# A change to a kernel

A Trainium2 kernel in Tile for eight cores. Each change is traced through the code before it is run; then its result is given, and at the end why.

## The inputs

From the reference program:

~~~python
D_MODEL = 1024
BATCH = 1
SEQ = 256
DEPTH = 1
GMLP_WIDTH = D_MODEL
GMLP_GROUPS = 4
GMLP_CHUNK = 128
N_HEADS = 8
HEAD_DIM = D_MODEL // N_HEADS
ATTN_WIDTH = N_HEADS * HEAD_DIM
MOBA_BLOCK = 256
MOBA_TOPK = 3
MOBA_QCHUNK = 16
N_EXPERTS = 32
TOP_K = 4
D_EXPERT = D_MODEL
SWIGLU_LIMIT = 7.0
SWIGLU_ALPHA = 1.702
MOE_BLOCK = 256
LN_EPS = 1e-5
DEEPNORM_ALPHA = (2 * DEPTH) ** 0.25
DEEPNORM_BETA = (8 * DEPTH) ** -0.25
IN_SPLITS = (GMLP_WIDTH, GMLP_WIDTH, ATTN_WIDTH, ATTN_WIDTH, ATTN_WIDTH, D_MODEL, D_MODEL)
IN_COLS = sum(IN_SPLITS)
kernel_name = "hybrid_gmlp_moba_moe_deepnorm"
_drawn_inputs = setup_float32
def setup_float32(seed: int = 0) -> dict:
    key = jax.random.key(0)
    ks = jax.random.split(key, 24)
    f32 = jnp.float32
    def nrm(k, shape, scale):
        return jax.random.normal(k, shape, f32) * scale
    D, L, E, F = D_MODEL, DEPTH, N_EXPERTS, D_EXPERT
    C, G = GMLP_CHUNK, GMLP_GROUPS
    return {
        "x": nrm(ks[0], (BATCH, SEQ, D), 1.0),
        "ln_in_g": 1.0 + nrm(ks[1], (D,), 0.02),
        "ln_in_b": nrm(ks[2], (D,), 0.02),
        "w_in": nrm(ks[3], (L, D, IN_COLS), D ** -0.5),
        "gmlp_ln_g": 1.0 + nrm(ks[4], (L, GMLP_WIDTH), 0.02),
        "gmlp_ln_b": nrm(ks[5], (L, GMLP_WIDTH), 0.02),
        "w_spatial": nrm(ks[6], (L, G, C, C), C ** -0.5),
        "b_spatial": 1.0 + nrm(ks[7], (L, G, C), 0.02),
        "w_branch_a": nrm(ks[8], (L, GMLP_WIDTH, D), GMLP_WIDTH ** -0.5),
        "w_branch_b": nrm(ks[9], (L, ATTN_WIDTH, D), ATTN_WIDTH ** -0.5),
        "w_out": nrm(ks[10], (L, D, D), DEEPNORM_BETA * D ** -0.5),
        "ln_mix_g": 1.0 + nrm(ks[11], (L, D), 0.02),
        "ln_mix_b": nrm(ks[12], (L, D), 0.02),
        "w_router": nrm(ks[13], (L, D, E), D ** -0.5),
        "b_router": nrm(ks[14], (L, E), 0.01),
        "w_up": nrm(ks[15], (L, E, D, 2 * F), D ** -0.5),
        "b_up": nrm(ks[16], (L, E, 2 * F), 0.01),
        "w_down": nrm(ks[17], (L, E, F, D), DEEPNORM_BETA * F ** -0.5),
        "b_down": nrm(ks[18], (L, E, D), 0.01),
        "ln_ffn_g": 1.0 + nrm(ks[19], (L, D), 0.02),
        "ln_ffn_b": nrm(ks[20], (L, D), 0.02),
    }
def setup_float32(seed=0):
    import zlib
    import numpy as np
    out = dict(_drawn_inputs(seed))
    spreads = {}
    factors = {'gmlp_ln_g': 74.075,
     'gmlp_ln_b': 79.767,
     'b_spatial': 58.538,
     'b_router': 3.477,
     'b_up': 8.0,
     'b_down': 8.0,
     'ln_ffn_g': 23.04,
     'ln_ffn_b': 23.807}
    for name, (base, spread) in spreads.items():
        noise = np.random.default_rng([zlib.crc32(name.encode()), seed]).standard_normal(out[name].shape)
        drawn = base * np.exp(spread * noise) if base else spread * noise
        out[name] = __import__('jax').numpy.asarray(drawn.astype(out[name].dtype))
    for name, factor in factors.items():
        out[name] = (out[name] * factor).astype(out[name].dtype)
    return out
def setup_inputs():
    return {k: jnp.asarray(v).astype(jnp.bfloat16) for k, v in setup_float32(0).items()}
~~~

## The kernel

This version passes the check below.

~~~python
from concourse import mybir
import concourse.bass as bass
C8 = ("core_a", "core_b", "hbm")
C4 = ("core_a", "core_b")
GROUPS = [list(range(8))]
BF = mybir.dt.bfloat16
FH = mybir.dt.float16
F32 = mybir.dt.float32
I32 = mybir.dt.int32
ALU = mybir.AluOpType
ACTF = mybir.ActivationFunctionType
ET = mybir.EngineType
AX = mybir.AxisListType
EPS = 1e-5
ALPHA = 2.0 ** 0.25
YS = 1.0 / 64.0
DEPTH = 4
NWARM = 13
def input_shard_spec():
    return {
        "gmlp_ln_g": (None, C8),
        "gmlp_ln_b": (None, C8),
        "w_spatial": (None, C4, None, None),
        "b_spatial": (None, C4, None),
        "w_branch_a": (None, None, C8),
        "w_branch_b": (None, None, C8),
        "w_out": (None, C8, None),
        "w_up": (None, C8, None, None),
        "b_up": (None, C8, None),
        "w_down": (None, C8, None, None),
        "b_down": (None, C8, None),
    }
def kernel(tc, ins, outs):
    nc = tc.nc
    v, s, g, pe, sy = nc.vector, nc.scalar, nc.gpsimd, nc.tensor, nc.sync
    with (
        tc.sbuf_pool(name="wts", bufs=1) as wp,
        tc.sbuf_pool(name="keep", bufs=1) as kp,
        tc.sbuf_pool(name="work", bufs=2) as rp,
        tc.psum_pool(name="ps", bufs=1) as pp,
    ):
        _body(tc, nc, v, s, g, pe, sy, wp, kp, rp, pp, ins, outs)
def _body(tc, nc, v, s, g, pe, sy, wp, kp, rp, pp, ins, outs):
    KB = 1024
    def PA():
        return pp.tile([128, 512], F32, name="pa", tag="A", bufs=4)
    def PB(dt=F32):
        return pp.tile([128, 2048 // mybir.dt.size(dt)], dt, name="pb", tag="B", bufs=4)
    def K(shape, dt, name):
        return kp.tile(shape, dt, name=name)
    def nbytes(shape, dt):
        n = mybir.dt.size(dt)
        for d in shape[1:]:
            n *= d
        return (n + 31) // 32 * 32
    off = [144 * KB]
    off2 = [144 * KB]
    def EA(shape, dt, name):
        off[0] -= nbytes(shape, dt)
        assert off[0] >= 96 * KB, off[0]
        return wp.tile(shape, dt, name=name, offset=off[0])
    def EB(shape, dt, name):
        off2[0] -= nbytes(shape, dt)
        assert off2[0] >= 124 * KB, off2[0]
        return wp.tile(shape, dt, name=name, offset=off2[0])
    pid = nc.partition_id(engines=[ET.SP, ET.Pool])
    xt = [EA([128, 1024], BF, f"x{t}") for t in range(2)]
    xh = [EA([128, 1024], FH, f"xh{t}") for t in range(2)]
    x = ins["x"][0]
    for t in range(2):
        sy.dma_start(out=xt[t][:], in_=x[t * 128:(t + 1) * 128, :])
    rows = EA([81, 128], BF, "rows")
    NT = 7
    win = [EA([128, 8, 128], BF, f"win{i}") for i in range(NT)]
    wb = EA([128, 8, 128], BF, "wb")
    xo = EA([128, 256], BF, "xo")
    def xo_load(t):
        sy.dma_start(
            out=xo[t * 64:(t + 1) * 64, :],
            in_=x[bass.ds(pid * 16 + t * 128, 16), :].rearrange("p (q c) -> q p c", q=4),
        )
    s.dma_start(out=rows[0:8, :], in_=ins["ln_in_g"][:].rearrange("(k c) -> k c", c=128))
    s.dma_start(out=rows[8:16, :], in_=ins["ln_in_b"][:].rearrange("(k c) -> k c", c=128))
    s.dma_start(out=rows[16:80, :], in_=ins["b_up"][0].rearrange("e (j c) -> (e j) c", c=128))
    s.dma_start(out=rows[80:81, :], in_=ins["gmlp_ln_g"][:, :])
    wsp = EA([128, 128], BF, "wsp")
    crow = EA([1, 256], BF, "crow")
    grow = EA([4, 6, 256], BF, "grow")
    wr = EA([128, 8, 32], BF, "wr")
    br = EA([1, 32], BF, "br")
    bd = K([4, 1024], BF, "bd")
    wa = EA([128, 8, 128], BF, "wa")
    wo = EA([128, 1024], BF, "wo")
    s.dma_start(out=wb[:], in_=ins["w_branch_b"][0].rearrange("(p k) c -> p k c", k=8))
    s.dma_start(out=wr[:], in_=ins["w_router"][0].rearrange("(k p) e -> p k e", p=128))
    def grow_load(en, i):
        k = ("ln_in_g", "ln_in_b", "ln_mix_g", "ln_mix_b", "ln_ffn_g", "ln_ffn_b")[i]
        a = ins[k][:] if len(ins[k].shape) == 1 else ins[k][0]
        en.dma_start(out=grow[:, i, :], in_=a.rearrange("(q c) -> q c", q=4))
    wv = ins["w_in"][0].rearrange("(k p) (s c) -> p k s c", p=128, s=NT)
    for n, i in enumerate((1, 0, 2, 3, 4, 5, 6)):
        sy.dma_start(out=win[i][:], in_=wv[:, :, i, bass.ds(pid * 128, 128)])
        if n == 1:
            sy.dma_start(out=wsp[:], in_=ins["w_spatial"][0, 0])
        if n in (1, 2):
            xo_load(n - 1)
        if n in (4, 5):
            grow_load(sy, n)
    sy.dma_start(out=wa[:], in_=ins["w_branch_a"][0].rearrange("(p k) c -> p k c", k=8))
    sy.dma_start(out=wo[:], in_=ins["w_out"][0])
    ident = K([128, 128], FH, "ident")
    v.memset(ident[:], 0.0)
    g.affine_select(out=ident[:], in_=ident[:], compare_op=ALU.not_equal, fill=1.0, base=0, pattern=[[-1, 128]], channel_multiplier=1)
    identb = K([128, 128], BF, "identb")
    v.tensor_copy(out=identb[:], in_=ident[:])
    mhalf = K([128, 2], F32, "mhalf")
    v.memset(mhalf[:], -0.5)
    junk = K([128, 1], F32, "junk")
    v.memset(junk[:], 0.0)
    s.activation(out=junk[:], in_=junk[:], func=ACTF.Gelu)
    mneg = K([128, 128], BF, "mneg")
    v.memset(mneg[:], 0.0)
    g.affine_select(out=mneg[:], in_=mneg[:], compare_op=ALU.is_ge, fill=1e30, base=0, pattern=[[-1, 128]], channel_multiplier=1)
    g.dma_start(out=crow[0:1, 0:128], in_=ins["gmlp_ln_b"][:, :])
    g.dma_start(out=crow[0:1, 128:256], in_=ins["b_spatial"][0])
    for i in range(4):
        grow_load(g, i)
    g.dma_start(out=br[:], in_=ins["b_router"][:, :])
    g.dma_start(out=bd[:], in_=ins["b_down"][0])
    wz = wp.tile([128, 512], BF, name="wz", offset=0)
    v.memset(wz[:], 0.0)
    pw = PA()
    for _ in range(NWARM):
        pe.matmul(pw[:], lhsT=wz[:, 0:128], rhs=wz[:], start=True, stop=True)
    stream = []
    Wg, Wu, Wd = {}, {}, {}
    def pace():
        n = len(stream)
        if n > DEPTH:
            tc.add_manual_dep(
                stream[-1].ins,
                stream[n - 1 - DEPTH].ins.name,
                mybir.DependencyInfo(mybir.DependencyClass.Sync, mybir.DependencyReason.DATA),
                reason="pace",
            )
    def load_expert(e):
        base = (e % 3) * 48 * KB
        up = ins["w_up"][0, e].rearrange("(k p) (h c n) -> p k h c n", p=128, h=2, c=4)
        fine = e < 2
        for c in range(4):
            for h, W in ((0, Wg), (1, Wu)):
                t = wp.tile([128, 8, 256], BF, name=f"w{h}{e}_{c}", offset=base + (2 * c + h) * 4 * KB)
                W[e, c] = t
                for k in ((0, 4), (4, 8)) if fine else ((0, 8),):
                    stream.append(sy.dma_start(out=t[:, k[0]:k[1], :], in_=up[:, k[0]:k[1], h, c, :]))
                    pace()
        if e == 3:
            for hh in range(2):
                for i in range(2):
                    t = wp.tile([128, 4, 512], BF, name=f"wd{e}_{hh}{i}", offset=base + (32 + (2 * hh + i) * 4) * KB)
                    src = ins["w_down"][0, e, i * 512:(i + 1) * 512, hh * 512:(hh + 1) * 512].rearrange("(j p) n -> p j n", p=128)
                    for j in range(4):
                        Wd[e, 4 * i + j, hh] = t[:, j, :]
                    for j in ((0, 2), (2, 4)) if hh and i else ((0, 4),):
                        stream.append(sy.dma_start(out=t[:, j[0]:j[1], :], in_=src[:, j[0]:j[1], :]))
                        pace()
            return
        for i in range(4):
            t = wp.tile([128, 2, 1024], BF, name=f"wd{e}_{i}", offset=base + (32 + i * 4) * KB)
            for j in range(2):
                for hh in range(2):
                    Wd[e, 2 * i + j, hh] = t[:, j, hh * 512:(hh + 1) * 512]
            for j in ((0, 1), (1, 2)) if fine else ((0, 2),):
                stream.append(
                    sy.dma_start(
                        out=t[:, j[0]:j[1], :],
                        in_=ins["w_down"][0, e, i * 256 + j[0] * 128:i * 256 + j[1] * 128, :].rearrange("(j p) n -> p j n", p=128),
                    )
                )
                pace()
    st_m = K([128, 2, 2], F32, "st_m")
    st_r = K([128, 8, 4], F32, "st_r")
    ya_m = K([128, 256], FH, "ya_m")
    yb_m = K([128, 256], FH, "yb_m")
    ya_r = EA([128, 8, 256], FH, "ya_r")
    yb_r = EA([128, 8, 256], FH, "yb_r")
    p_m = EB([128, 2, 1024], FH, "p_m")
    p_r = K([128, 2, 1024], FH, "p_r")
    h_m = K([128, 256], BF, "h_m")
    h_r = K([128, 2, 1024], BF, "h_r")
    G_m = K([32, 32], F32, "G_m")
    G_r = K([128, 2, 4], F32, "G_r")
    f_r = p_r
    o_m = K([128, 256], BF, "o_m")
    o_r = h_r
    shared = [st_r, ya_r, yb_r, p_r, h_r, G_r]
    with tc.collective(replica_groups=GROUPS, shared_outs=[t[:] for t in shared], sems=14) as cc:
        sems = list(cc.sems)
        def xchg(dst, src, i, src_ap=None, **kw):
            inc = cc.remote_dma_broadcast_einops(
                dst[:], src[:] if src_ap is None else src_ap, remote_sem=sems[i], **kw)
            cc.wait_inc(sems[i], inc, acquire=[dst[:]])
        cols = K([128, 81], F32, "cols")
        ptr = PB(BF)
        pe.transpose(ptr[:, 0:81], rows[:], identb[0:81, 0:81])
        v.tensor_copy(out=cols[:], in_=ptr[:, 0:81])
        for _ in range(4):
            pe.matmul(pw[:], lhsT=wz[:, 0:128], rhs=wz[:], start=True, stop=True)
        hT = EA([128, 8, 2, 128], FH, "hT")
        for t in range(2):
            bs = rp.tile([128, 2, 6], F32, name="bs")
            for i in range(2):
                v.bn_stats(out=bs[:, i, :], in_=xt[t][:, i * 512:(i + 1) * 512])
            mv = rp.tile([128, 2], F32, name="mv")
            v.bn_aggr(out=mv[:], in_=bs[:])
            rs = rp.tile([128, 1], F32, name="rs")
            v.tensor_scalar(out=rs[:], in0=mv[:, 1:2], scalar1=EPS, scalar2=None, op0=ALU.add)
            g.tensor_tensor(out=rs[:], in0=rs[:], in1=mhalf[:, 0:1], op=ALU.pow)
            v.tensor_scalar(out=xh[t][:], in0=xt[t][:], scalar1=mv[:, 0:1], scalar2=rs[:], op0=ALU.subtract, op1=ALU.mult)
        pk = [PB(FH) for _ in range(2)]
        for t in range(2):
            for k in range(8):
                o = pk[k // 4][:].rearrange("p (k t n) -> p k t n", k=4, t=2)[:, k % 4, t, :]
                pe.transpose(o, xh[t][:, k * 128:(k + 1) * 128], ident[:])
        for k in range(8):
            o = hT[:, k].rearrange("p t n -> p (t n)")
            i = pk[k // 4][:].rearrange("p (k n) -> p k n", k=4)[:, k % 4, :]
            if k < 4:
                v.tensor_scalar(out=o, in0=i, scalar1=cols[:, k:k + 1], scalar2=cols[:, 8 + k:9 + k], op0=ALU.mult, op1=ALU.add)
            else:
                s.activation(out=o, in_=i, func=ACTF.Identity, bias=cols[:, 8 + k:9 + k], scale=cols[:, k:k + 1])
        def projT(i):
            p = PA()
            for k in range(8):
                pe.matmul(p[:, 0:256], lhsT=win[i][:, k, :], rhs=hT[:, k].rearrange("p t n -> p (t n)"), start=(k == 0), stop=(k == 7))
            return p
        def projN(i):
            p = PA()
            for t in range(2):
                for k in range(8):
                    pe.matmul(p[:, t * 128:(t + 1) * 128], lhsT=hT[:, k, t, :], rhs=win[i][:, k, :], start=(k == 0), stop=(k == 7))
            return p
        va = EA([128, 2, 128], F32, "va")
        p = projN(1)
        s.activation(out=va[:].rearrange("p t c -> p (t c)"), in_=p[:, 0:256], func=ACTF.Gelu)
        for t in range(2):
            bs = rp.tile([128, 6], F32, name="bs1")
            v.bn_stats(out=bs[:], in_=va[:, t, :])
            v.bn_aggr(out=st_m[:, t, :], in_=bs[:])
            v.scalar_tensor_tensor(out=st_m[:, t, 1:2], in0=st_m[:, t, 0:1], scalar=st_m[:, t, 0:1], in1=st_m[:, t, 1:2], op0=ALU.mult, op1=ALU.add)
        v.tensor_scalar(out=st_m[:, :, 1:2], in0=st_m[:, :, 1:2], scalar1=EPS, scalar2=None, op0=ALU.add)
        xchg(st_r, st_m, 0, src_ap=st_m[:].rearrange("p t m -> p (t m)"), repeat="R p f -> S p R f")
        uT = K([128, 256], F32, "uT")
        p = projT(0)
        s.activation(out=uT[:], in_=p[:, 0:256], func=ACTF.Gelu)
        qT = EA([128, 256], FH, "qT")
        p = projT(2)
        v.tensor_scalar(out=qT[:], in0=p[:, 0:256], scalar1=-(128.0 ** -0.5), scalar2=None, op0=ALU.mult)
        kT = EA([128, 256], FH, "kT")
        p = projT(3)
        s.copy(out=kT[:], in_=p[:, 0:256])
        vt = EA([128, 2, 128], FH, "vt")
        p = projN(4)
        v.tensor_copy(out=vt[:].rearrange("p t c -> p (t c)"), in_=p[:, 0:256])
        sc = []
        for t in range(2):
            p = PB()
            pe.matmul(p[:, 0:128 * (t + 1)], lhsT=qT[:, t * 128:(t + 1) * 128], rhs=kT[:, 0:128 * (t + 1)], start=True, stop=False)
            pe.matmul(p[:, t * 128:t * 128 + 128], lhsT=identb[:], rhs=mneg[:], start=False, stop=True)
            sc.append(p)
        ex = EB([128, 2, 256], FH, "ex")
        D = EB([128, 2, 128], FH, "D")
        for t in range(2):
            n = 128 * (t + 1)
            mn = rp.tile([128, 1], F32, name="mn")
            v.tensor_reduce(out=mn[:], in_=sc[t][:, 0:n], axis=AX.X, op=ALU.min)
            sm = rp.tile([128, 1], F32, name="sm")
            s.activation(out=ex[:, t, 0:n], in_=sc[t][:, 0:n], func=ACTF.Exp, bias=mn[:], scale=-1.0, accum_out=sm[:])
            v.reciprocal(out=sm[:], in_=sm[:])
            v.tensor_scalar(out=D[:, t, :], in0=ident[:], scalar1=sm[:], scalar2=None, op0=ALU.mult)
        PT0 = EB([128, 256], FH, "PT0")
        PT1 = EB([128, 128], FH, "PT1")
        p = PB()
        pe.matmul(p[:, 0:128], lhsT=ex[:, 0, 0:128], rhs=D[:, 0, :], start=True, stop=True)
        pe.matmul(p[:, 128:256], lhsT=ex[:, 1, 0:128], rhs=D[:, 1, :], start=True, stop=True)
        pe.matmul(p[:, 256:384], lhsT=ex[:, 1, 128:256], rhs=D[:, 1, :], start=True, stop=True)
        v.tensor_copy(out=PT0[:], in_=p[:, 0:256])
        v.tensor_copy(out=PT1[:], in_=p[:, 256:384])
        p = PB()
        pe.matmul(p[:, 0:256], lhsT=vt[:, 0, :], rhs=PT0[:], start=True, stop=False)
        pe.matmul(p[:, 128:256], lhsT=vt[:, 1, :], rhs=PT1[:], start=False, stop=True)
        v.tensor_copy(out=yb_m[:], in_=p[:, 0:256])
        xchg(yb_r, yb_m, 2, repeat="R (c k) f -> S (R c) k f", sizes={"k": 8})
        gts = []
        for i, scl in ((5, 0.5), (6, 0.5 * YS)):
            p = projT(i)
            th = EB([128, 256], F32, f"th{i}")
            s.activation(out=th[:], in_=p[:, 0:256], func=ACTF.Tanh, scale=0.5)
            v.tensor_scalar(out=th[:], in0=th[:], scalar1=1.0, scalar2=scl, op0=ALU.add, op1=ALU.mult)
            gts.append(th)
        g.affine_select(out=wsp[:], in_=wsp[:], compare_op=ALU.is_ge, fill=0.0, base=0, pattern=[[-1, 128]], channel_multiplier=1)
        p = PB(BF)
        pe.transpose(p[:, 0:128], wsp[:], identb[:])
        wT = EB([128, 128], BF, "wT")
        v.tensor_copy(out=wT[:], in_=p[:, 0:128])
        onec = K([128, 1], BF, "onec")
        v.memset(onec[:], 1.0)
        p = PB()
        pe.matmul(p[0:1, 0:128], lhsT=onec[:], rhs=wT[:], start=True, stop=True)
        rsum = K([1, 128], F32, "rsum")
        s.copy(out=rsum[:], in_=p[0:1, 0:128])
        crf = K([1, 256], F32, "crf")
        v.tensor_copy(out=crf[:], in_=crow[:])
        onef = K([1, 128], F32, "onef")
        v.memset(onef[:], 1.0)
        p = PB()
        pe.matmul(p[:, 0:128], lhsT=crf[0:1, 0:128], rhs=rsum[:], start=True, stop=False)
        pe.matmul(p[:, 0:128], lhsT=onef[:], rhs=crf[0:1, 128:256], start=False, stop=True)
        Rb = EB([128, 2, 128], F32, "Rb")
        for t in range(2):
            s.copy(out=Rb[:, t, :], in_=p[:, 0:128])
        mall = K([128, 2, 2], F32, "mall")
        v.tensor_reduce(out=mall[:].rearrange("p t m -> p (t m)"), in_=st_r[:].rearrange("p r f -> p f r"), axis=AX.X, op=ALU.add)
        v.tensor_scalar(out=mall[:], in0=mall[:], scalar1=0.125, scalar2=None, op0=ALU.mult)
        v2 = K([128, 2], F32, "v2")
        v.tensor_tensor(out=v2[:], in0=mall[:, :, 0], in1=mall[:, :, 0], op=ALU.mult)
        v.tensor_tensor(out=v2[:], in0=v2[:], in1=mall[:, :, 1], op=ALU.subtract)
        v.tensor_scalar(out=v2[:], in0=v2[:], scalar1=-1.0, scalar2=EPS, op0=ALU.mult, op1=ALU.max)
        g.tensor_tensor(out=v2[:], in0=v2[:], in1=mhalf[:], op=ALU.pow)
        vn = EB([128, 2, 128], FH, "vn")
        p = PB()
        for t in range(2):
            v.tensor_scalar(out=vn[:, t, :], in0=va[:, t, :], scalar1=mall[:, t, 0:1], scalar2=v2[:, t:t + 1], op0=ALU.subtract, op1=ALU.mult)
            pe.matmul(p[:, t * 128:(t + 1) * 128], lhsT=vn[:, t, :], rhs=wT[:], start=True, stop=True)
        vs = EB([128, 256], F32, "vs")
        v.scalar_tensor_tensor(out=vs[:], in0=p[:, 0:256], scalar=cols[:, 80:81], in1=Rb[:].rearrange("p t c -> p (t c)"), op0=ALU.mult, op1=ALU.add)
        v.scalar_tensor_tensor(out=ya_m[:], in0=vs[:], scalar=YS, in1=uT[:], op0=ALU.mult, op1=ALU.mult)
        xchg(ya_r, ya_m, 1, repeat="R (c k) f -> S (R c) k f", sizes={"k": 8})
        identf = K([128, 128], F32, "identf")
        v.tensor_copy(out=identf[:], in_=ident[:])
        b0 = K([128, 32], FH, "b0")
        b1 = K([128, 32], FH, "b1")
        v.memset(b0[:], 0.0)
        v.memset(b1[:], 0.0)
        b0f = K([128, 16], F32, "b0f")
        v.tensor_reduce(out=b0f[:], in_=identf[:].rearrange("p (r q) -> p q r", r=8), axis=AX.X, op=ALU.add)
        v.tensor_copy(out=b0[:, 0:16], in_=b0f[:])
        v.tensor_copy(out=b1[:, 16:32], in_=b0[:, 0:16])
        bq = K([128, 2, 4, 16], F32, "bq")
        for t in range(2):
            v.tensor_reduce(
                out=bq[:, t, 0, :], in_=identf[:, t * 64:(t + 1) * 64].rearrange("k (q p) -> k p q", q=4),
                axis=AX.X, op=ALU.add)
        v.tensor_scalar(out=bq[:, :, 0, :], in0=bq[:, :, 0, :], scalar1=0.25, scalar2=None, op0=ALU.mult)
        for q in range(1, 4):
            v.tensor_copy(out=bq[:, :, q, :], in_=bq[:, :, 0, :])
        bsel = K([4, 128], BF, "bsel")
        v.memset(bsel[:], 1.0)
        bs4 = bsel[:].rearrange("k (t q p) -> k t q p", t=2, q=4)
        g.affine_select(out=bs4, in_=bs4, compare_op=ALU.is_equal, fill=0.0, base=0, pattern=[[0, 2], [1, 4], [0, 16]], channel_multiplier=-1)
        epsr = K([1, 2], F32, "epsr")
        v.memset(epsr[:, 0:1], 0.0)
        v.memset(epsr[:, 1:2], EPS)
        gains = K([128, 6, 256], BF, "gains")
        for i in range(3):
            p = PB()
            pe.matmul(p[:], lhsT=bsel[:], rhs=grow[:, 2 * i:2 * i + 2, :].rearrange("q i c -> q (i c)"), start=True, stop=True)
            s.copy(out=gains[:, 2 * i:2 * i + 2, :].rearrange("q i c -> q (i c)"), in_=p[:])
        bqs = K([128, 128], F32, "bqs")
        v.tensor_scalar(out=bqs[:], in0=bq[:].rearrange("k t q p -> k (t q p)"), scalar1=1.0 / 256.0, scalar2=None, op0=ALU.mult)
        def ln_own(src, sq, gi, out, square=True):
            if square:
                xs = rp.tile([128, 256], FH, name="xs", bufs=1)
                v.scalar_tensor_tensor(out=xs[:], in0=src, scalar=1.0, in1=src, op0=ALU.mult, op1=ALU.mult, accum_out=sq[:, 1:2])
            p = PB()
            pe.matmul(p[:, 0:2], lhsT=onef[:], rhs=epsr[:], start=True, stop=False)
            pe.matmul(p[:, 0:2], lhsT=bqs[:], rhs=sq[:], start=False, stop=True)
            m2 = rp.tile([128, 1], F32, name="m2")
            v.tensor_scalar(out=m2[:], in0=p[:, 0:1], scalar1=p[:, 0:1], scalar2=-1.0, op0=ALU.mult, op1=ALU.mult)
            rs = rp.tile([128, 1], F32, name="rso")
            v.tensor_scalar(out=rs[:], in0=m2[:], scalar1=p[:, 1:2], scalar2=EPS, op0=ALU.add, op1=ALU.max)
            g.tensor_tensor(out=rs[:], in0=rs[:], in1=mhalf[:, 0:1], op=ALU.pow)
            xn = rp.tile([128, 256], F32, name="xn", bufs=1)
            v.scalar_tensor_tensor(out=xn[:], in0=src, scalar=p[:, 0:1], in1=gains[:, 2 * gi, :], op0=ALU.subtract, op1=ALU.mult)
            v.scalar_tensor_tensor(out=out, in0=xn[:], scalar=rs[:], in1=gains[:, 2 * gi + 1, :], op0=ALU.mult, op1=ALU.add)
        sq0 = K([128, 2], F32, "sq0")
        v.tensor_reduce(out=sq0[:, 0:1], in_=xo[:], axis=AX.X, op=ALU.add)
        h0 = K([128, 256], F32, "h0")
        ln_own(xo[:], sq0, 0, h0[:])
        v.tensor_scalar(out=h0[:], in0=h0[:], scalar1=ALPHA, scalar2=None, op0=ALU.mult)
        wrf = EB([128, 8, 32], F32, "wrf")
        v.tensor_copy(out=wrf[:], in_=wr[:])
        brf = K([1, 32], F32, "brf")
        v.tensor_copy(out=brf[:], in_=br[:])
        pb_ = PA()
        for k in range(8):
            pe.matmul(pb_[:, 0:256], lhsT=wb[:, k, :], rhs=yb_r[:, k, :], start=(k == 0), stop=(k == 7))
        mb = EB([128, 256], F32, "mb")
        v.tensor_tensor(out=mb[:], in0=pb_[:, 0:256], in1=gts[1][:], op=ALU.mult)
        pa_ = PA()
        for k in range(8):
            pe.matmul(pa_[:, 0:256], lhsT=wa[:, k, :], rhs=ya_r[:, k, :], start=(k == 0), stop=(k == 7))
        ma = EB([128, 256], F32, "ma")
        mT = EB([128, 256], FH, "mT")
        v.tensor_tensor(out=ma[:], in0=pa_[:, 0:256], in1=gts[0][:], op=ALU.mult)
        v.tensor_tensor(out=mT[:], in0=ma[:], in1=mb[:], op=ALU.add)
        for t in range(2):
            for hh in range(2):
                p = PA()
                pe.matmul(p[:], lhsT=mT[:, t * 128:(t + 1) * 128], rhs=wo[:, hh * 512:(hh + 1) * 512], start=True, stop=True)
                o = p_m[:, t, hh * 512:(hh + 1) * 512]
                if hh == 0:
                    v.tensor_copy(out=o, in_=p[:])
                else:
                    s.copy(out=o, in_=p[:])
        xchg(p_r, p_m, 3, rearrange="R (S p) t n -> S (R p) t n")
        def fold(src, parts=((0, 0), (0, 1), (1, 0), (1, 1)), p=None, first=True):
            p = PB() if p is None else p
            for t, a in parts:
                j = t * 2 + a
                for h_, bm in ((0, b0), (1, b1)):
                    q = 2 * a + h_
                    pe.matmul(
                        p[32 * j:32 * j + 32, 0:256], lhsT=bm[:], rhs=src[:, t, q * 256:(q + 1) * 256],
                        start=(first and h_ == 0), stop=(h_ == 1), skip_group_check=not first)
            return p
        p = fold(p_r)
        h1 = K([128, 256], F32, "h1")
        sq1 = K([128, 2], F32, "sq1")
        v.scalar_tensor_tensor(out=h1[:], in0=p[:, 0:256], scalar=1.0 / YS, in1=h0[:], op0=ALU.mult, op1=ALU.add, accum_out=sq1[:, 0:1])
        h2 = K([128, 256], F32, "h2")
        ln_own(h1[:], sq1, 1, h2[:])
        s.copy(out=h_m[:], in_=h2[:])
        inc = cc.remote_dma_broadcast_einops(
            h_r[:], h_m[:], remote_sem=sems[4], repeat="R (t q p) c -> S (R p) t (q c)", sizes={"t": 2, "q": 4})
        cc.wait_inc(sems[4], inc, acquire=[h_r[:]])
        p = PB()
        for i in range(2):
            pe.transpose(p[:, i * 128:(i + 1) * 128], h2[:, i * 128:(i + 1) * 128], identf[:])
        h2T = EB([128, 2, 4, 32], F32, "h2T")
        for i in range(2):
            (v.tensor_copy if i == 0 else s.copy)(
                out=h2T[:, i].rearrange("c q (t p) -> c t q p", t=2),
                in_=p[:, i * 128:(i + 1) * 128].rearrange("c (t q p) -> c t q p", t=2, q=4),
            )
        p = PB()
        for i in range(2):
            for q in range(4):
                pe.matmul(p[0:32, 0:32], lhsT=h2T[:, i, q, :], rhs=wrf[:, q * 2 + i, :], start=(q == 0 and i == 0), stop=False)
        pe.matmul(p[0:32, 0:32], lhsT=onef[0:1, 0:32], rhs=brf[:], start=False, stop=True)
        pw2 = PA()
        for _ in range(7):
            pe.matmul(pw2[:], lhsT=identb[:], rhs=h_r[:, 0, 0:512], start=True, stop=True)
        lg = K([32, 32], F32, "lg")
        v.tensor_copy(out=lg[:], in_=p[0:32, 0:32])
        t8 = K([32, 8], F32, "t8")
        v.max(out=t8[:], in_=lg[:])
        nm = K([32, 1], F32, "nm")
        v.tensor_scalar(out=nm[:], in0=t8[:, 0:1], scalar1=-1.0, scalar2=None, op0=ALU.mult)
        eg = K([32, 32], F32, "eg")
        s.activation(out=eg[:], in_=lg[:], func=ACTF.Exp, bias=nm[:])
        gsum = K([32, 1], F32, "gsum")
        v.scalar_tensor_tensor(out=eg[:], in0=lg[:], scalar=t8[:, 3:4], in1=eg[:], op0=ALU.is_ge, op1=ALU.mult, accum_out=gsum[:])
        v.reciprocal(out=gsum[:], in_=gsum[:])
        v.tensor_scalar(out=G_m[:], in0=eg[:], scalar1=gsum[:], scalar2=None, op0=ALU.mult)
        inc = cc.remote_dma_broadcast_einops(
            G_r[:], G_m[:], remote_sem=sems[5], rearrange="R (t p) (S e) -> S (R p) t e", sizes={"t": 2, "S": 8})
        cc.wait_inc(sems[5], inc, acquire=[G_r[:]])
        s.activation(out=junk[0:32, :], in_=eg[:, 0:1], func=ACTF.Silu)
        v.tensor_scalar(out=h2[:], in0=h2[:], scalar1=ALPHA, scalar2=None, op0=ALU.mult)
        for e in range(4):
            load_expert(e)
        uinc = K([128, 128], FH, "uinc")
        v.memset(uinc[:], 1.0)
        g.affine_select(out=uinc[:], in_=uinc[:], compare_op=ALU.is_ge, fill=0.0, base=0, pattern=[[1, 128]], channel_multiplier=-1)
        ones = K([128, 128], FH, "ones")
        v.memset(ones[:], 1.0)
        iota1 = K([128, 384], FH, "iota1")
        for o_ in (0, 64):
            g.iota(iota1[:, o_:384 if o_ else 64], pattern=[[1, 320 if o_ else 64]], base=1, channel_multiplier=0, allow_small_or_imprecise_dtypes=True)
        colu = K([128, 4, 8], F32, "colu")
        v.tensor_scalar(
            out=colu[:], in0=cols[:, 16:80].rearrange("p (e j) -> p e j", e=4)[:, :, 8:16],
            scalar1=7.0, scalar2=None, op0=ALU.add,
        )
        XeT = [K([128, 8, 256], BF, f"XeT{i}") for i in range(2)]
        ST = K([128, 2, 3, 256], FH, "ST")
        Dg = K([128, 2, 2, 128], FH, "Dg")
        A = K([128, 8, 320], FH, "actT")
        v.memset(A[:, :, 256:320], 0.0)
        ye0 = K([128, 512], BF, "ye0")
        ye = K([128, 2, 1024], BF, "ye")
        GG = [K([128, 2, 256], FH, f"gg{i}") for i in range(2)]
        RL = [K([128, 2, 256], FH, f"rl{i}") for i in range(2)]
        SG = [K([128, 2, 256], FH, f"sg{i}") for i in range(2)]
        for t_ in SG + RL:
            v.memset(t_[:], 0.0)
        m = K([128, 2, 4], FH, "m")
        v.tensor_scalar(out=m[:], in0=G_r[:], scalar1=0.0, scalar2=None, op0=ALU.is_gt)
        ppos = PB()
        pe.matmul(ppos[:, 0:8], lhsT=uinc[:], rhs=m[:].rearrange("p t e -> p (t e)"), start=True, stop=False)
        pe.matmul(ppos[:, 4:8], lhsT=ones[:], rhs=m[:, 0, :], start=False, stop=True)
        pcnt = PB()
        for t in range(2):
            pe.matmul(pcnt[0:1, 0:4], lhsT=ones[:, 0:1], rhs=m[:, t, :], start=(t == 0), stop=(t == 1))
        ci = K([1, 12], I32, "ci")
        cf = K([1, 8], F32, "cf")
        v.tensor_scalar(out=ci[:, 0:4], in0=pcnt[0:1, 0:4], scalar1=32.0, scalar2=None, op0=ALU.max)
        for b in range(2):
            v.tensor_scalar(out=cf[:, 4 * b:4 * b + 4], in0=pcnt[0:1, 0:4], scalar1=64.5 + 128 * b, scalar2=511.0, op0=ALU.is_gt, op1=ALU.mult)
        v.tensor_scalar(out=ci[:, 4:12], in0=cf[:], scalar1=1.0, scalar2=None, op0=ALU.add)
        pos = K([128, 2, 4], F32, "pos")
        v.tensor_tensor(out=pos[:].rearrange("p t e -> p (t e)"), in0=ppos[:, 0:8], in1=m[:].rearrange("p t e -> p (t e)"), op=ALU.mult)
        G16 = K([128, 2, 4], FH, "G16")
        Gs = K([128, 2, 4], F32, "Gs")
        S = K([128, 4, 2, 384], BF, "S")
        def build_S(e):
            for t in range(2):
                v.tensor_scalar(out=S[:, e, t, :], in0=iota1[:], scalar1=pos[:, t, e:e + 1], scalar2=None, op0=ALU.is_equal)
        with tc.manual_schedule(engines={ET.PE, ET.Activation, ET.DVE, ET.Pool}):
            R1 = {}
            ENG = (("pe", pe, ET.PE), ("s", s, ET.Activation), ("v", v, ET.DVE))
            _, vals = nc.values_load_multi_w_load_instructions(
                ci[0:1, :], engines=[x_[2] for x_ in ENG], min_val=1, max_val=512,
                skip_runtime_bounds_check_because="the counts are clamped to 32..256 tokens and the widths are 1 or 512 by construction")
            def regs(e):
                for nm_, en, _et in ENG:
                    n = vals[e]
                    R1[nm_, "n", e] = en.shape_register(e)
                    en.move_shape([R1[nm_, "n", e]], [[(1, n)]])
                    if nm_ != "pe":
                        R1[nm_, "x", e] = en.shape_register(8 + e)
                        en.move_shape([R1[nm_, "x", e]], [[(1, n), (256, 2)]])
            def regs2(e):
                for b in (1, 2):
                    for nm_, en, _et in ENG:
                        R1[nm_, b, e] = en.shape_register(16 + 2 * e + b - 1)
                        en.move_shape([R1[nm_, b, e]], [[(1, vals[4 * b + e])]])
            def dyn(ap, who, kind, e):
                return ap.shape_from_register(R1[who, kind, e])
            def gather(e):
                for kk in range(4):
                    p = PB()
                    for k2 in range(2):
                        k = kk * 2 + k2
                        for t in range(2):
                            pe.matmul(
                                dyn(p[:, k2 * 256:(k2 + 1) * 256], "pe", "n", e), lhsT=h_r[:, t, k * 128:(k + 1) * 128],
                                rhs=dyn(S[:, e, t, 64:320], "pe", "n", e), start=(t == 0), stop=(t == 1))
                    o = XeT[e % 2][:, 2 * kk:2 * kk + 2, :]
                    i = p[:].rearrange("p (k n) -> p k n", k=2)
                    if kk % 2 == 0:
                        v.tensor_copy(out=dyn(o, "v", "x", e), in_=dyn(i, "v", "x", e))
                    else:
                        s.activation(out=dyn(o, "s", "x", e), in_=dyn(i, "s", "x", e), func=ACTF.Copy)
            def diag(e):
                for t in range(2):
                    v.tensor_scalar(out=Dg[:, e % 2, t, :], in0=ident[:], scalar1=Gs[:, t, e:e + 1], scalar2=None, op0=ALU.mult)
            def slots(e):
                p, q = PB(), PB()
                for t in range(2):
                    cs = slice(t * 128, (t + 1) * 128)
                    for o, lt in (
                        (p[:, cs], S[:, e, t, 0:128]),
                        (q[:, cs], S[:, e, t, 128:256]),
                        (q[:, 256 + t * 128:256 + (t + 1) * 128], S[:, e, t, 256:384]),
                    ):
                        pe.matmul(o, lhsT=lt, rhs=Dg[:, e % 2, t, :], start=True, stop=True)
                v.tensor_copy(out=ST[:, e % 2, 0, :], in_=p[:, 0:256])
                s.copy(out=ST[:, e % 2, 1:3, :].rearrange("p b n -> p (b n)"), in_=q[:])
            def fill(p, n):
                for _ in range(n):
                    pe.matmul(p[:], lhsT=identb[:], rhs=h_r[:, 0, 0:512], start=True, stop=True, skip_group_check=True)
            def up(e):
                pend = None
                def finish(c):
                    i = c % 2
                    v.tensor_scalar(out=dyn(RL[i][:], "v", "x", e), in0=dyn(RL[i][:], "v", "x", e), scalar1=14.0, scalar2=-6.0, op0=ALU.min, op1=ALU.add)
                    v.tensor_tensor(out=A[:, 2 * c:2 * c + 2, 0:256], in0=SG[i][:], in1=RL[i][:], op=ALU.mult)
                for c in range(4):
                    i = c % 2
                    pgu = []
                    for W in (Wg, Wu):
                        p = PB()
                        if e == 3 and c:
                            fill(p, 3)
                        for jj in range(2):
                            for k in range(8):
                                pe.matmul(
                                    dyn(p[:, jj * 256:(jj + 1) * 256], "pe", "n", e),
                                    lhsT=W[e, c][:, k, jj * 128:(jj + 1) * 128],
                                    rhs=dyn(XeT[e % 2][:, k, :], "pe", "n", e), start=(k == 0), stop=(k == 7))
                        pgu.append(p)
                    for jj in range(2):
                        j = 2 * c + jj
                        v.tensor_scalar(
                            out=dyn(GG[i][:, jj, :], "v", "n", e), in0=dyn(pgu[0][:, jj * 256:(jj + 1) * 256], "v", "n", e),
                            scalar1=cols[:, 16 + e * 16 + j:17 + e * 16 + j], scalar2=7.0, op0=ALU.add, op1=ALU.min)
                    for jj in range(2):
                        j = 2 * c + jj
                        s.activation(
                            out=dyn(RL[i][:, jj, :], "s", "n", e), in_=dyn(pgu[1][:, jj * 256:(jj + 1) * 256], "s", "n", e),
                            func=ACTF.Relu, bias=colu[:, e, j:j + 1])
                    s.activation(out=dyn(SG[i][:], "s", "x", e), in_=dyn(GG[i][:], "s", "x", e), func=ACTF.Silu, scale=1.702)
                    if c == 0 and e < 3:
                        regs(e + 1)
                        regs2(e + 1)
                    if c == 2:
                        if e < 3:
                            gather(e + 1)
                        else:
                            combine(e - 1)
                            slots(e)
                    if pend is not None:
                        finish(pend)
                    pend = c
                finish(pend)
            def more(e, p, b, j, hh):
                pe.matmul(
                    dyn(p[:], "pe", b, e), lhsT=A[:, j, 128 * b - 64:128 * b + 64],
                    rhs=dyn(Wd[e, j, hh], "pe", b, e), start=(j == 0), stop=(j == 7))
            def down(e):
                for b, hh in ((1, 0), (1, 1), (2, 0), (2, 1)):
                    p = PB()
                    for j in range(8):
                        more(e, p, b, j, hh)
                    o, i = ye[:, b - 1, hh * 512:(hh + 1) * 512], p[:]
                    if hh == 0:
                        v.tensor_copy(out=dyn(o, "v", b, e), in_=dyn(i, "v", b, e))
                    else:
                        s.activation(out=dyn(o, "s", b, e), in_=dyn(i, "s", b, e), func=ACTF.Copy)
                p0 = PB()
                for j in range(8):
                    for hh in range(2):
                        pe.matmul(p0[64 * hh:64 * hh + 64, :], lhsT=A[:, j, 0:64], rhs=Wd[e, j, hh], start=(j == 0), stop=(j == 7))
                v.tensor_copy(out=ye0[:], in_=p0[:])
            f_m = [[wp.tile([128, 512], FH, name=f"f_m{t}{hh}", offset=(48 + 2 * t + hh) * KB) for hh in range(2)] for t in range(2)]
            def send_half(hh):
                for t in range(2):
                    if t:
                        s.copy(out=f_m[t][hh][:], in_=Y[t][hh][:])
                    else:
                        v.tensor_copy(out=f_m[t][hh][:], in_=Y[t][hh][:])
                for t in (1, 0):
                    o = f_r[:, t, hh * 512:(hh + 1) * 512]
                    inc = cc.remote_dma_broadcast_einops(
                        o, f_m[t][hh][:], remote_sem=sems[6 + 2 * t + hh], rearrange="R (S p) n -> S (R p) n")
                    cc.wait_inc(sems[6 + 2 * t + hh], inc, acquire=[o])
            yz = wp.tile([128, 2, 512], BF, name="yz", offset=52 * KB)
            def down_half(hh):
                e = 3
                p0 = [PB() for _ in range(2)]
                q = [PB() for _ in range(2)]
                for js in ((0, 1, 2, 3), (4, 5), (6, 7)) if hh else ((0, 1, 2, 3), (4, 5, 6, 7)):
                    for j in js:
                        for b in (1, 2):
                            more(e, q[b - 1], b, j, hh)
                    for j in js:
                        for n in range(2):
                            pe.matmul(
                                p0[n][64 * n:64 * n + 64, 0:256], lhsT=A[:, j, 0:64],
                                rhs=Wd[e, j, hh][:, n * 256:(n + 1) * 256], start=(j == 0), stop=(j == 7))
                s.copy(out=yz[0:64, hh, 0:256], in_=p0[0][0:64, 0:256])
                v.tensor_copy(out=yz[64:128, hh, 256:512], in_=p0[1][64:128, 0:256])
                for b in (1, 2):
                    v.tensor_copy(
                        out=dyn(ye[:, b - 1, hh * 512:(hh + 1) * 512], "v", b, e), in_=dyn(q[b - 1][:], "v", b, e))
                for t in range(2):
                    pe.matmul(
                        Y[t][hh][:], lhsT=ST[:, e % 2, 0, t * 128:(t + 1) * 128], rhs=yz[:, hh, :],
                        start=False, stop=False, skip_group_check=True)
                for t in range(2):
                    rest(e, t, hh)
                send_half(hh)
            def rest(e, t, hh):
                for b in (1, 2):
                    pe.matmul(
                        dyn(Y[t][hh][:], "pe", b, e), lhsT=ST[:, e % 2, b, t * 128:(t + 1) * 128],
                        rhs=dyn(ye[:, b - 1, hh * 512:(hh + 1) * 512], "pe", b, e),
                        start=False, stop=(e == 3 and b == 2), skip_group_check=True)
            def combine(e):
                for t in range(2):
                    for hh in range(2):
                        pe.matmul(
                            Y[t][hh][:], lhsT=ST[64 * hh:64 * hh + 64, e % 2, 0, t * 128:(t + 1) * 128],
                            rhs=ye0[64 * hh:64 * hh + 64, :], start=False, stop=False, skip_group_check=True)
                    for hh in range(2):
                        rest(e, t, hh)
            regs(0)
            build_S(0)
            gather(0)
            v.tensor_copy(out=G16[:], in_=G_r[:])
            v.tensor_scalar(out=Gs[:], in0=G_r[:], scalar1=1.0 / 1.702, scalar2=None, op0=ALU.mult)
            for e in range(1, 4):
                build_S(e)
            regs2(0)
            p = PB(FH)
            for t in range(2):
                pe.transpose(p[0:4, t * 128:(t + 1) * 128], G16[:, t, :], ident[:])
            GT = K([4, 256], FH, "GT")
            s.copy(out=GT[:], in_=p[0:4, 0:256])
            diag(0)
            slots(0)
            Y = [[PA() for _ in range(2)] for _ in range(2)]
            for e in range(4):
                up(e)
                if e == 0:
                    for t in range(2):
                        for hh in range(2):
                            pe.matmul(Y[t][hh][:], lhsT=GT[:, t * 128:(t + 1) * 128], rhs=bd[:, hh * 512:(hh + 1) * 512], start=True, stop=False, skip_group_check=True)
                if 0 < e < 3:
                    combine(e - 1)
                if 0 < e < 3:
                    slots(e)
                if e < 3:
                    diag(e + 1)
                    down(e)
                if e == 2:
                    v.memset(yz[:], 0.0)
            for hh in range(2):
                down_half(hh)
            pf = [PB() for _ in range(2)]
            for p in pf:
                pe.matmul(p[:, 0:256], lhsT=identf[:], rhs=h2[:], start=True, stop=False, skip_group_check=True)
        sq2 = K([128, 2], F32, "sq2")
        for hh in range(2):
            for t in (1, 0):
                for p in pf:
                    fold(f_r, ((t, hh),), p, False)
        xs = rp.tile([128, 256], FH, name="xs", bufs=1)
        s.activation(out=xs[:], in_=pf[1][:, 0:256], func=ACTF.Square, accum_out=sq2[:, 1:2])
        v.tensor_reduce(out=sq2[:, 0:1], in_=pf[0][:, 0:256], axis=AX.X, op=ALU.add)
        ln_own(pf[0][:, 0:256], sq2, 2, o_m[:], False)
        for t in range(2):
            for hh in range(2):
                o = o_r[:, t, hh * 512:(hh + 1) * 512]
                j = t * 64 + hh * 32
                inc = cc.remote_dma_broadcast_einops(
                    o, o_m[j:j + 32, :], remote_sem=sems[10 + 2 * t + hh],
                    repeat="R (q p) c -> S (R p) (q c)", sizes={"q": 2})
                cc.wait_inc(sems[10 + 2 * t + hh], inc, acquire=[o])
    for t in range(2):
        for hh in range(2):
            cs = slice(hh * 512, (hh + 1) * 512)
            sy.dma_start(out=outs[0][0, t * 128:(t + 1) * 128, cs], in_=o_r[:, t, cs])
~~~

## The check

Each version is built for the chip and then run in the instruction-level simulator with its race detector on. The run must end, and the outputs must be finite and agree with the reference within bounds. A version can fail by a data race, a semaphore race, a deadlock, NaN or inf, wrong values, a read of memory that it has not written, or a refusal by the build. The simulator fills memory that was never written with NaN and refuses most reads of bytes that still belong to an earlier tile. Tile gives a tile its slot at its first write; tiles of one tag take their slots in the order in which the code first writes them, while other ready work may be reordered; a deadlock over slots is found when the kernel is built. The race detector takes semaphore waits and drains, with what follows from them, as order. Queue order serves between TensorE's matmuls and transposes, except in the row-tile case below; on another engine it does not order a compute instruction's write after an earlier compute instruction's read, whatever the distance. It also counts as data races, when nothing orders them, two engines on one PSUM bank and 32-partition quadrant, reads included; two matmuls from different row tiles of one tiling mode into one bank and quadrant; and two Pool instructions in which different Q7 cores both read or both write the same 16 partitions, the cores being counted from each operand's start partition. A wait on an engine's compute instruction covers its earlier compute instructions. Most reads of SBUF or PSUM bytes last written under another tensor's name are refused, padding included.

## Change 1, to the kernel above

~~~diff
--- before.py
+++ after.py
@@ -368,10 +368,9 @@
             s.copy(out=gains[:, 2 * i:2 * i + 2, :].rearrange("q i c -> q (i c)"), in_=p[:])
         bqs = K([128, 128], F32, "bqs")
         v.tensor_scalar(out=bqs[:], in0=bq[:].rearrange("k t q p -> k (t q p)"), scalar1=1.0 / 256.0, scalar2=None, op0=ALU.mult)
-        def ln_own(src, sq, gi, out, square=True):
-            if square:
-                xs = rp.tile([128, 256], FH, name="xs", bufs=1)
-                v.scalar_tensor_tensor(out=xs[:], in0=src, scalar=1.0, in1=src, op0=ALU.mult, op1=ALU.mult, accum_out=sq[:, 1:2])
+        def ln_own(src, sq, gi, out):
+            xs = rp.tile([128, 256], FH, name="xs", bufs=1)
+            v.scalar_tensor_tensor(out=xs[:], in0=src, scalar=1.0, in1=src, op0=ALU.mult, op1=ALU.mult, accum_out=sq[:, 1:2])
             p = PB()
             pe.matmul(p[:, 0:2], lhsT=onef[:], rhs=epsr[:], start=True, stop=False)
             pe.matmul(p[:, 0:2], lhsT=bqs[:], rhs=sq[:], start=False, stop=True)
@@ -414,15 +413,13 @@
                 else:
                     s.copy(out=o, in_=p[:])
         xchg(p_r, p_m, 3, rearrange="R (S p) t n -> S (R p) t n")
-        def fold(src, parts=((0, 0), (0, 1), (1, 0), (1, 1)), p=None, first=True):
+        def fold(src, parts=((0, 0), (0, 1), (1, 0), (1, 1)), p=None):
             p = PB() if p is None else p
             for t, a in parts:
                 j = t * 2 + a
                 for h_, bm in ((0, b0), (1, b1)):
                     q = 2 * a + h_
-                    pe.matmul(
-                        p[32 * j:32 * j + 32, 0:256], lhsT=bm[:], rhs=src[:, t, q * 256:(q + 1) * 256],
-                        start=(first and h_ == 0), stop=(h_ == 1), skip_group_check=not first)
+                    pe.matmul(p[32 * j:32 * j + 32, 0:256], lhsT=bm[:], rhs=src[:, t, q * 256:(q + 1) * 256], start=(h_ == 0), stop=(h_ == 1))
             return p
         p = fold(p_r)
         h1 = K([128, 256], F32, "h1")
@@ -570,7 +567,7 @@
                 s.copy(out=ST[:, e % 2, 1:3, :].rearrange("p b n -> p (b n)"), in_=q[:])
             def fill(p, n):
                 for _ in range(n):
-                    pe.matmul(p[:], lhsT=identb[:], rhs=h_r[:, 0, 0:512], start=True, stop=True, skip_group_check=True)
+                    pe.matmul(p[:], lhsT=identb[:], rhs=S[:, 0].rearrange("p t n -> p (t n)")[:, 0:512], start=True, stop=True, skip_group_check=True)
             def up(e):
                 pend = None
                 def finish(c):
@@ -646,32 +643,31 @@
                     inc = cc.remote_dma_broadcast_einops(
                         o, f_m[t][hh][:], remote_sem=sems[6 + 2 * t + hh], rearrange="R (S p) n -> S (R p) n")
                     cc.wait_inc(sems[6 + 2 * t + hh], inc, acquire=[o])
-            yz = wp.tile([128, 2, 512], BF, name="yz", offset=52 * KB)
-            def down_half(hh):
+            def down_half(hh, F):
                 e = 3
-                p0 = [PB() for _ in range(2)]
+                p0 = PB()
                 q = [PB() for _ in range(2)]
                 for js in ((0, 1, 2, 3), (4, 5), (6, 7)) if hh else ((0, 1, 2, 3), (4, 5, 6, 7)):
                     for j in js:
                         for b in (1, 2):
                             more(e, q[b - 1], b, j, hh)
                     for j in js:
-                        for n in range(2):
-                            pe.matmul(
-                                p0[n][64 * n:64 * n + 64, 0:256], lhsT=A[:, j, 0:64],
-                                rhs=Wd[e, j, hh][:, n * 256:(n + 1) * 256], start=(j == 0), stop=(j == 7))
-                s.copy(out=yz[0:64, hh, 0:256], in_=p0[0][0:64, 0:256])
-                v.tensor_copy(out=yz[64:128, hh, 256:512], in_=p0[1][64:128, 0:256])
+                        n = j % 2
+                        pe.matmul(
+                            p0[64 * n:64 * n + 64, :], lhsT=A[:, j, 0:64],
+                            rhs=Wd[e, j, hh], start=(j < 2), stop=(j >= 6))
+                    fill(F, 2 if js[0] == 0 else 1)
+                s.copy(out=ye0[:], in_=p0[:])
                 for b in (1, 2):
                     v.tensor_copy(
                         out=dyn(ye[:, b - 1, hh * 512:(hh + 1) * 512], "v", b, e), in_=dyn(q[b - 1][:], "v", b, e))
                 for t in range(2):
                     pe.matmul(
-                        Y[t][hh][:], lhsT=ST[:, e % 2, 0, t * 128:(t + 1) * 128], rhs=yz[:, hh, :],
+                        Y[t][hh][:], lhsT=ST[:, e % 2, 0, t * 128:(t + 1) * 128], rhs=ye0[:],
                         start=False, stop=False, skip_group_check=True)
-                for t in range(2):
                     rest(e, t, hh)
                 send_half(hh)
+                fill(F, 4 if hh else 1)
             def rest(e, t, hh):
                 for b in (1, 2):
                     pe.matmul(
@@ -715,22 +711,16 @@
                 if e < 3:
                     diag(e + 1)
                     down(e)
-                if e == 2:
-                    v.memset(yz[:], 0.0)
+            F = PB()
             for hh in range(2):
-                down_half(hh)
-            pf = [PB() for _ in range(2)]
-            for p in pf:
-                pe.matmul(p[:, 0:256], lhsT=identf[:], rhs=h2[:], start=True, stop=False, skip_group_check=True)
+                down_half(hh, F)
         sq2 = K([128, 2], F32, "sq2")
+        pf = PB()
         for hh in range(2):
             for t in (1, 0):
-                for p in pf:
-                    fold(f_r, ((t, hh),), p, False)
-        xs = rp.tile([128, 256], FH, name="xs", bufs=1)
-        s.activation(out=xs[:], in_=pf[1][:, 0:256], func=ACTF.Square, accum_out=sq2[:, 1:2])
-        v.tensor_reduce(out=sq2[:, 0:1], in_=pf[0][:, 0:256], axis=AX.X, op=ALU.add)
-        ln_own(pf[0][:, 0:256], sq2, 2, o_m[:], False)
+                fold(f_r, ((t, hh),), pf)
+        v.scalar_tensor_tensor(out=h1[:], in0=pf[:, 0:256], scalar=1.0, in1=h2[:], op0=ALU.mult, op1=ALU.add, accum_out=sq2[:, 0:1])
+        ln_own(h1[:], sq2, 2, o_m[:])
         for t in range(2):
             for hh in range(2):
                 o = o_r[:, t, hh * 512:(hh + 1) * 512]
~~~

### Trace

1. Hunks, in the diff's order.
 a. `ln_own` loses `square`; `xs` and the square sum into `sq[:, 1:2]` are now always made.
 b. `fold` loses `first`; each call now starts its own group at `h_ == 0`, output quadrant `32*j`.
 c. `fill` reads `S[:, 0]` flattened, columns 0:512, in place of `h_r[:, 0, 0:512]`.
 d. `yz` (2 KiB at 52 KB) goes. `down_half` takes `F`; one bank `p0` with j split by parity; ACT copies it to `ye0`; the Y matmul reads `ye0`; `rest` moves into the same t loop; fills are added.
 e. The memset of `yz` and the two `pf` seed matmuls go; `F = PB()` is added.
 f. The tail uses one `pf`, allocated after the manual schedule; DVE forms `h1 = pf + h2`, with a sum into `sq2[:, 0:1]`, then `ln_own(h1[:], ...)`.

2. Hunk a, callers. The calls are `ln_own(xo[:], sq0, 0, h0[:])`, `ln_own(h1[:], sq1, 1, h2[:])` and the last one. None passes a fifth argument. `xs` has one slot in `rp` and is written three times, all on DVE; its tile is never read afterwards. The generated dependencies cover the reuse.

3. Hunk b, fold for `p_r`. Four parts give j = 0,1,2,3, starts 0, 32, 64, 96. In each, `b0` has start, `b1` has stop: the same flags as before with `first=True`. This call is unchanged.

4. Fold for `f_r`. First trip hh=0, t=1: j=2, partitions 64:96, q=0 start, q=1 stop. Then t=0: j=0. Then hh=1: j=3, j=1. Does a start clear another part's bits? By the Trainium skill's PSUM page, on trn2 a start clears the bank only on the 32-partition quadrants written, and each part owns one quadrant, so no open group loses bits. All four quadrants of columns 0:256 are written before the read of `pf[:, 0:256]`. All contractions are over 128 rows, so there is one row tile and queue order serves.

5. Is the layout the one that `h2` has? Row is 32(2t+a)+16h_+p = 64t+16(2a+h_)+p, that is t, q, p with q=2a+h_. `h1` from `fold(p_r)` has the same layout, and `h2` comes from it. The sum matches element by element.

6. Value of the residual. The removed seed added `identf.T @ h2` = `h2`, already multiplied by ALPHA. The new line adds `h2` with scalar 1.0. Equal. `sq2[:, 0:1]` was the row sum of `pf`; `accum_out` gives the row sum of `h1`. `sq2[:, 1:2]` was the ACT Square; `ln_own` writes it from `h1`. Both columns are written before `rhs=sq[:]`. Operands: one PSUM input and one SBUF input on DVE, fp32 output, which is legal.

7. `h1` is rewritten. Its earlier readers are DVE instructions of the second `ln_own`; `h2` follows from them, PE transposes it, and DVE later waits on PE for `lg` and `ppos`. That chain orders the old reads before the new write.

8. Hunk c. `S` is [128, 4, 2, 384] BF; `S[:, 0]` is [128, 2, 384] with contiguous rows of 768, so 0:512 is inside. Is it all written? `build_S(0)` writes all 384 columns for both t from `iota1`, whose two iotas fill 0:64 and 64:384. Nothing rewrites `S` later. Both matmul operands are BF. N is 512 fp32, one bank.

9. Does fill race with arrivals in `o_r = h_r`? It no longer reads `h_r`; the last local reader is `gather(3)` in `up(2)`, before the Y results that are sent. No remote write touches `S`.

10. Hunk d, the parity split. hh=0: js=(0,1,2,3): j=0 → partitions 0:64 start; j=1 → 64:128 start; j=2,3 accumulate. js=(4..7): j=4,5 accumulate; j=6 stops half 0, j=7 stops half 1. hh=1 has (0..3),(4,5),(6,7), with the same flags. Starts touch quadrants 0-1 and 2-3 separately, so neither clears the other. These are column tiles with the same 128-row contraction; intervening matmuls go to `q` and `F`, other banks. `Wd[3, j, hh]` is `t[:, j, :]`, 512 wide, matching `p0`.

11. Is summing the halves right? `ye0[0:64]` holds the even-j sum and `ye0[64:128]` the odd-j sum, both for token slots 0:64 of `A`. The matmul contracts 128 rows of `ST[:, 1, 0, ...]`. Those rows come from `S` columns 0:128, whose iota values are 1..64 then 1..64. Rows 0:64 and 64:128 are thus duplicates, and the product is ST·(even+odd), the full sum over j. The former arrangement used the duplicate with zeros in `yz` instead. Rounding two bf16 partials adds little error.

12. Is anything unwritten in `A` or `ye0`? `finish` writes A 0:256 for both j of each c; `SG` and `RL` were zeroed. `p0` is fully written: two 64-row halves by 512 columns. `s.copy(out=ye0[:])` writes all of `ye0` before its reads.

13. `ye0` reuse. Last earlier reader: `combine(2)` on PE inside `up(3)`. ACT's copy at hh=0 reads `p0`, written by PE later than that, and waits on PE. At hh=1 ACT again waits for `p0` stop at j=7, issued after hh=0's Y matmuls. Matmuls complete in program order, so this also covers the old reads. `rest` reads `ye`, written by DVE before it in both halves, unchanged.

14. PSUM collisions. ACT reads `p0` while DVE reads `q[0]`, `q[1]`: three banks. `send_half` has ACT on Y[1], DVE on Y[0]. `F` is only written by PE. Row `fill(F, 1)` after `send_half(0)` touches neither.

15. Tag B slots, bufs=4. First writes in order: q0, q1, p0, F; then q0', q1', p0' in hh=1; then `pf`; then the `ln_own` tile. F stays held to the last fill, leaving three slots for three tiles. q0' needs hh=0's copy to finish; that copy needs only hh=0 matmuls. `pf` and the `ln_own` tile need two slots, freed by copies or by the last fill. No cycle.

16. Removed `yz`: no other user. `f_m` occupies 48 to 52 KB as before. Moving `rest` beside each t changes only order between distinct Y banks; the final `stop` still falls at b=2.

17. Waits removed with the seeds: PE's wait on `h2`. DVE now reads `h2`, which it wrote itself, long before; the generated dependency covers it. `f_r` reads keep `acquire=[o]`.

18. Weighing. No step left a fault. The riskiest new access is the 128-row read of `ye0` against `ST[..., 0, ...]`; it is closed by the iota pair giving 1..64 twice, and by `start=(j < 2)` with `n = j % 2`. The next is F held across both halves, closed by the count of three further tiles. The forecast is a pass.

Verdict before the run: it passes the check (chance of passing: 91 in 100).

### Result

The version passed the check.

## Why change 1 passed

A near version failed with a data race:

~~~text
concourse.bass_interp.WorkerRaceCondition: Worker process crashed during simulation: 1 (exit code 1), 2 (exit code 1), 3 (exit code 1), 4 (exit code 1), 5 (exit code 1), 6 (exit code 1), 7 (exit code 1), 8 (exit code 1)
Worker 1 raised bass_rust.RaceCondition: Multi-core race on h_r_204: prior op issued by core 0, current op issued by core 7 (detected on core 0)
WRITE(h_r_204) without proper synchronization with prior op READ(h_r_204) which is core 0 PE instruction #2099, but this WRITE is only synchronized with core 0 PE instructions through #2091.
[cut]
~~~

From that version to this one:

~~~diff
--- before.py
+++ after.py
@@ -568,5 +568,5 @@
             def fill(p, n):
                 for _ in range(n):
-                    pe.matmul(p[:], lhsT=identb[:], rhs=h_r[:, 0, 0:512], start=True, stop=True, skip_group_check=True)
+                    pe.matmul(p[:], lhsT=identb[:], rhs=S[:, 0].rearrange("p t n -> p (t n)")[:, 0:512], start=True, stop=True, skip_group_check=True)
             def up(e):
                 pend = None
~~~

The easiest place to break is the late `fill(F, 4 if hh else 1)`, which comes after `send_half(hh)`. Since `o_r = h_r`, the closing broadcasts from every core overwrite `h_r`.

Core 7 sends `o_m` only after its `f_r` reads have waited for all senders' counts. Core 0 sends its share once its copies of `Y` are done. The copies wait on the `Y` matmuls, and a wait on an engine's compute instruction covers its earlier compute instructions. Fills issued after the last `Y` matmul lie outside that chain, and nothing in the exchange waits for them.

The near version's `fill` read `h_r[:, 0, 0:512]`. Its message reports a write from core 7 against core 0 PE `#2099`, synchronized only through `#2091`. Every other PE read of `h_r` comes before the last `Y` matmul and is covered, so `#2099` is one of the four fills after the last `send_half`.

The passing line reads `S[:, 0]` instead. `build_S(0)` writes it, nothing rewrites it, and it is not in `shared`. The last local PE read of `h_r` is then `gather(3)`, before the sent `Y` results.

In the kernel before the change, `fill` also read `h_r`, but ran only in `up(3)`, ahead of the final `Y` matmuls. The rule on waits comes from the check's text, the missing order from the message.

The trace in hindsight. The forecast was right. Step 9 decided it: it asked whether fill races with arrivals in `o_r = h_r` and closed it with the new operand, with `gather(3)` in `up(2)` as the last local reader, and with no remote write reaching `S`. It left out the chain through `f_r` and the position of the last fills after `send_half`. Step 8 showed that all 384 columns of `S` are written. Step 18 named the `ye0` read and the slots held by `F` as the riskiest points, while the near version failed at the place that step 9 had closed. The pass settles the slot count of step 15 when the kernel is built, and the duplicated rows of step 11 in the simulator; nothing was run on a chip.

To carry over. When filler matmuls are added after a core's last send, check that their operands are not in a shared buffer that peers overwrite once that send has arrived; work issued after the send is not covered by it.
